# A change to a kernel

A Trainium2 kernel in Tile. Each change is traced through the code before it is run; then its result is given, and at the end why.

## The inputs

From the reference program:

~~~python
D_MODEL = 1024
BATCH = 1
SEQ = 512
DEPTH = 2
HEAD_DIM = 64
BLOCK = 128
LRU_WIDTH = D_MODEL // 2
LRU_BLOCKS = 8
LRU_BLOCK = LRU_WIDTH // LRU_BLOCKS
CONV_WIDTH = 4
LRU_C = 8.0
FOX_HEADS = (D_MODEL // 2) // HEAD_DIM
DIL_HEADS = (D_MODEL // 2) // HEAD_DIM
DIL_PATTERN = ((128, 1), (512, 4), (2048, 16))
SWA_Q_HEADS = (D_MODEL // 2) // HEAD_DIM
SWA_KV_HEADS = 2
SWA_WINDOW = 128
MEM_LEN = 256
XA_HEADS = 4
XA_HEAD_DIM = D_MODEL // XA_HEADS
D_FF = 4 * D_MODEL
ROPE_THETA = 10000.0
EPS = 1e-6
N_EVEN = (DEPTH + 1) // 2
N_ODD = DEPTH // 2
FOX_W = FOX_HEADS * HEAD_DIM
DIL_W = DIL_HEADS * HEAD_DIM
SWA_QW = SWA_Q_HEADS * HEAD_DIM
SWA_KW = SWA_KV_HEADS * HEAD_DIM
AB_IN = 2 * LRU_WIDTH + 3 * FOX_W + FOX_HEADS
AB_MIX = LRU_WIDTH + FOX_W
CD_IN = 3 * DIL_W + SWA_QW + 2 * SWA_KW
CD_MIX = DIL_W + SWA_QW
kernel_name = "hybrid_rglru_fox_dilated_swa_trunk"
_drawn_inputs = setup_inputs
def setup_inputs(seed: int = 0) -> dict:
    key = jax.random.key(seed)
    ks = iter(jax.random.split(key, 40))
    f32 = jnp.float32
    def nrm(shape, scale):
        return scale * jax.random.normal(next(ks), shape, f32)
    def gain(shape):
        return 1.0 + 0.05 * jax.random.normal(next(ks), shape, f32)
    a8 = jax.random.uniform(next(ks), (N_EVEN, LRU_WIDTH), f32, 0.9, 0.999)
    a0 = a8 ** (1.0 / LRU_C)
    lru_lambda = jnp.log(a0) - jnp.log1p(-a0)
    return {
        "x": nrm((BATCH, SEQ, D_MODEL), 1.0),
        "mem": nrm((BATCH, MEM_LEN, D_MODEL), 1.0),
        "ab_norm": gain((N_EVEN, D_MODEL)),
        "ab_w_in": nrm((N_EVEN, D_MODEL, AB_IN), D_MODEL ** -0.5),
        "ab_conv_w": nrm((N_EVEN, CONV_WIDTH, LRU_WIDTH), CONV_WIDTH ** -0.5),
        "ab_conv_b": nrm((N_EVEN, LRU_WIDTH), 0.05),
        "lru_w_a": nrm((N_EVEN, LRU_BLOCKS, LRU_BLOCK, LRU_BLOCK), LRU_BLOCK ** -0.5),
        "lru_b_a": nrm((N_EVEN, LRU_WIDTH), 0.05),
        "lru_w_i": nrm((N_EVEN, LRU_BLOCKS, LRU_BLOCK, LRU_BLOCK), LRU_BLOCK ** -0.5),
        "lru_b_i": nrm((N_EVEN, LRU_WIDTH), 0.05),
        "lru_lambda": lru_lambda,
        "fox_b_f": jax.random.uniform(next(ks), (N_EVEN, FOX_HEADS), f32, 1.0, 4.0),
        "ab_w_out": nrm((N_EVEN, AB_MIX, D_MODEL), AB_MIX ** -0.5),
        "cd_norm": gain((N_ODD, D_MODEL)),
        "cd_w_in": nrm((N_ODD, D_MODEL, CD_IN), D_MODEL ** -0.5),
        "cd_sink": nrm((N_ODD, SWA_Q_HEADS), 0.5),
        "cd_w_out": nrm((N_ODD, CD_MIX, D_MODEL), CD_MIX ** -0.5),
        "xa_norm": gain((DEPTH, D_MODEL)),
        "xa_mem_norm": gain((DEPTH, D_MODEL)),
        "xa_w_q": nrm((DEPTH, D_MODEL, D_MODEL), D_MODEL ** -0.5),
        "xa_w_kv": nrm((DEPTH, D_MODEL, 2 * D_MODEL), D_MODEL ** -0.5),
        "xa_w_o": nrm((DEPTH, D_MODEL, D_MODEL), D_MODEL ** -0.5),
        "mlp_norm": gain((DEPTH, D_MODEL)),
        "mlp_w_up": nrm((DEPTH, D_MODEL, D_FF), D_MODEL ** -0.5),
        "mlp_w_down": nrm((DEPTH, D_FF, D_MODEL), D_FF ** -0.5),
        "final_norm": gain((D_MODEL,)),
    }
def setup_inputs(seed=0):
    import zlib
    import numpy as np
    out = dict(_drawn_inputs(seed))
    spreads = {}
    factors = {'lru_b_a': 8.0,
     'lru_b_i': 8.0,
     'cd_norm': 4.137,
     'cd_sink': 37.099,
     'xa_norm': 8.0,
     'xa_mem_norm': 5.948}
    for name, (base, spread) in spreads.items():
        noise = np.random.default_rng([zlib.crc32(name.encode()), seed]).standard_normal(out[name].shape)
        drawn = base * np.exp(spread * noise) if base else spread * noise
        out[name] = __import__('jax').numpy.asarray(drawn.astype(out[name].dtype))
    for name, factor in factors.items():
        out[name] = (out[name] * factor).astype(out[name].dtype)
    return out
~~~

## The kernel

This version passes the check below. Parts that the changes do not touch are left out, as marked.

~~~python
import math
from contextlib import ExitStack
import numpy as np
import concourse.bass as bass
import concourse.tile as tile
from concourse import mybir
F32 = mybir.dt.float32
F32R = mybir.dt.float32r
BF16 = mybir.dt.bfloat16
AF = mybir.ActivationFunctionType
ALU = mybir.AluOpType
AX = mybir.AxisListType
PSUM = bass.MemoryType.PSUM
S = 512
D = 1024
MEM = 256
EPS = 1e-6
NEG = -1e30
# ... lines 19 to 28 left out
def build(ctx, tc, a):
    nc = tc.nc
    V, A, G, T, SY = nc.vector, nc.scalar, nc.gpsimd, nc.tensor, nc.sync
    cst = ctx.enter_context(tc.tile_pool(name="cst", bufs=1))
    big = ctx.enter_context(tc.tile_pool(name="big", bufs=1))
    wp = ctx.enter_context(tc.tile_pool(name="wp", bufs=3))
    wk = ctx.enter_context(tc.tile_pool(name="wk", bufs=1))
# ... lines 36 to 39 left out
    BUFS = {"hgh": 8, "hgl": 8, "acth": 8, "actl": 8, "qkh": 4, "qkl": 4, "vh": 4, "vl": 4,
            "kv": 8, "pth": 4, "ptl": 4}
    cnt = [0]
    def t2k(tag, dt=F32, shape=None):
        cnt[0] += 1
        return wk.tile(shape or [128, 512], dt, tag=tag, name=f"{tag}_{cnt[0]}", bufs=BUFS[tag])
    def pmm():
        cnt[0] += 1
        return psm.tile([128, 512], F32, tag="mm", name=f"mm_{cnt[0]}", bufs=3)
    def psc():
        cnt[0] += 1
        return pss.tile([128, 512], F32, tag="s", name=f"s_{cnt[0]}", bufs=2)
    def ptr():
        cnt[0] += 1
        return pst.tile([128, 512], F32, tag="t", name=f"t_{cnt[0]}", bufs=2)
    def ppv():
        cnt[0] += 1
        return pst.tile([128, 512], F32, tag="pv", name=f"pv_{cnt[0]}", bufs=1)
    def small(w, tag="sm", bufs=6, dt=F32):
        cnt[0] += 1
        return sm.tile([128, w], dt, tag=f"{tag}{w}", name=f"{tag}_{cnt[0]}", bufs=bufs)
    par = cst.tile([128, NPAR], F32, name="par")
    SY.dma_start(out=par, in_=a["par"])
    def col(name, i):
# ... lines 64 to 96 stand in the diff
            V.tensor_tensor(out=lo, in0=src, in1=hi.bitcast(F32), op=ALU.subtract)
        else:
            A.activation(out=hi, in_=src, func=AF.Copy, scale=scale)
            V.scalar_tensor_tensor(out=lo, in0=src, scalar=scale, in1=hi.bitcast(F32),
                                   op0=ALU.mult, op1=ALU.subtract)
# ... lines 102 to 112 stand in the diff
                SY.dma_start(out=raw, in_=src)
                hi_lo(h, lo, raw)
        return h, lo
    def mm3(ps, wh, wl, xh, xl, start, stop):
# ... lines 117 to 126 stand in the diff
                h, lo = st["w"]
# ... lines 128 to 139 stand in the diff
                    st["ps"] = pmm()
                h, lo = st["w"]
                x = xs[k0 + k]
# ... lines 143 to 154 stand in the diff
                    st["w"] = [c.rearrange("p (k m) -> p k m", k=2) for c in chunk(srcs[kk])]
                h, lo = st["w"]
                k = 2 * kk + k2
                for b in range(nb):
                    c = slice(b * 128, (b + 1) * 128)
                    xh, xl = xs[k][0][:, c], xs[k][1][:, c]
                    T.matmul(st["ps"][b], lhsT=xh, rhs=h[:, k2, :], start=k == 0, stop=False)
                    T.matmul(st["ps"][b], lhsT=xh, rhs=lo[:, k2, :], start=False, stop=False)
                    T.matmul(st["ps"][b], lhsT=xl, rhs=h[:, k2, :], start=False, stop=k == 7)
                if k == 7:
                    for b in range(nb):
# ... lines 166 to 173 stand in the diff
        return h, lo
    class Stats:
        def __init__(self, nb=4):
            cnt[0] += 1
            self.nb, self.n, self.i = nb, nb * 128, cnt[0]
            self.ssq = wk.tile([128, S], F32, tag="ssq", name=f"ssq_{self.i}", bufs=1)[:, :self.n]
        def add(self, e, src, eng=G):
            n = self.n
            if e == 0:
                A.activation(out=self.ssq, in_=src, func=AF.Square)
            elif e < 7:
                q = wk.tile([128, S], F32, tag="sq", name=f"sq_{self.i}_{e}", bufs=2)[:, :n]
                A.activation(out=q, in_=src, func=AF.Square)
                eng.tensor_tensor(out=self.ssq, in0=self.ssq, in1=q, op=ALU.add)
                if e == 6:
                    self.a = (t2k("kv", F32R)[:, :n], t2k("kv", F32R)[:, :n])
                    hi_lo(self.a[0], self.a[1], self.ssq)
            else:
                self.b = (t2k("kv", F32R)[:, :n], t2k("kv", F32R)[:, :n])
                A.activation(out=self.b[0], in_=src, func=AF.Square)
                q = wk.tile([128, S], F32, tag="sq", name=f"sq_{self.i}_{e}", bufs=2)[:, :n]
                V.tensor_tensor(out=q, in0=src, in1=src, op=ALU.mult)
                V.tensor_tensor(out=self.b[1], in0=q, in1=self.b[0].bitcast(F32), op=ALU.subtract)
        def rstd(self):
            nb = self.nb
# ... lines 199 to 212 left out
    def spread(r, nb=4):
        ps = ptr()
# ... lines 215 to 218 left out
    Rt = cst.tile([128, S], F32, name="Rt")
    def log1p_of(out, e, w, tag):
        d = small(w, tag=tag)
        V.tensor_scalar(out=d, in0=e, scalar1=2.0, scalar2=None, op0=ALU.add)
        V.reciprocal(out=d, in_=d)
        V.tensor_tensor(out=d, in0=d, in1=e, op=ALU.mult)
        d2 = small(w, tag=tag)
        V.tensor_tensor(out=d2, in0=d, in1=d, op=ALU.mult)
        acc = small(w, tag=tag)
        V.tensor_scalar(out=acc, in0=d2, scalar1=1.0 / 17, scalar2=1.0 / 15, op0=ALU.mult, op1=ALU.add)
# ... lines 229 to 231 left out
        V.tensor_tensor(out=acc, in0=acc, in1=d, op=ALU.mult)
        V.tensor_scalar(out=out, in0=acc, scalar1=2.0, scalar2=None, op0=ALU.mult)
    def abs_of(out, z, w, tag):
        V.tensor_scalar(out=out, in0=z, scalar1=-1.0, scalar2=None, op0=ALU.mult)
        V.tensor_tensor(out=out, in0=out, in1=z, op=ALU.max)
    def soft(p, i, ps, bias, dens, sink=None):
        w = bias.shape[1]
        nm = small(1, tag="nm")
        V.tensor_tensor_reduce(out=p, in0=ps[:, :w], in1=bias, scale=-0.125,
                               scalar=3.0e38 if sink is None else sink[1],
                               op0=ALU.add, op1=ALU.min, accum_out=nm)
        A.activation(out=p, in_=p, func=AF.Exp, scale=-1.0, bias=nm, accum_out=dens[:, i:i + 1])
        if sink is not None:
            es = small(1, tag="es")
            A.activation(out=es, in_=sink[0], func=AF.Exp, bias=nm)
            V.tensor_tensor(out=dens[:, i:i + 1], in0=dens[:, i:i + 1], in1=es, op=ALU.add)
        V.reciprocal(out=dens[:, i:i + 1], in_=dens[:, i:i + 1])
        G.tensor_scalar(out=p, in0=p, scalar1=dens[:, i:i + 1], scalar2=1.0, op0=ALU.mult, op1=ALU.mult)
    def to_pt(blocks, n):
        ps = ptr()
        for src, c in blocks:
            T.transpose(ps[:, c:c + 128], src, ident)
        h, lo = t2k("pth", F32R), t2k("ptl", F32R)
        hi_lo(h[:, :n], lo[:, :n], ps[:, :n])
        return h, lo
    def evac_half(y, r0, ps):
        A.activation(out=y[0][r0:r0 + 64, :], in_=ps[r0:r0 + 64, :], func=AF.Copy)
# ... lines 259 to 265 stand in the diff
            self.w = [128 * (i + 1 - self.k0[i]) for i in range(4)]
            self.off = [sum(self.w[:i]) for i in range(4)]
        def score(self, i):
            if i == 3:
                cnt[0] += 1
                self.P = wk.tile([128, 1280], F32, tag="p", name=f"p_{cnt[0]}", bufs=2)
                self.den = small(4, tag="den", bufs=4)
                self.bias_of = self.bias()
            q, k = self.qk()
            rows = slice(64 * self.hh, 64 * self.hh + 64)
            w, ks = self.w[i], slice(self.k0[i] * 128, self.k0[i] * 128 + self.w[i])
            ps = psc()
            qc = slice(i * 128, (i + 1) * 128)
            mm3(ps[:, :w], q[0][rows, qc], q[1][rows, qc], k[0][rows, ks], k[1][rows, ks], True, self.mask is None)
            if self.mask is not None:
                T.matmul(ps[:, w - 128:w], lhsT=self.mask()[0], rhs=self.mask()[1], start=False, stop=True)
            soft(self.P[:, self.off[i]:self.off[i] + w], i, ps, self.bias_of(i), self.den, self.sink)
        def tr(self, j):
            if j == 3:
                self.pt = {}
            iq = range(j, min(4, j + 2) if self.window else 4)
            bl = []
            for i in iq:
                c = self.off[i] + (j - self.k0[i]) * 128
                bl.append((self.P[:, c:c + 128], (i - j) * 128))
            self.pt[j] = (*to_pt(bl, 128 * len(bl)), 128 * len(bl))
        def pv(self, j):
            if j == 3:
                self.po = ppv()
            h, lo, n = self.pt[j]
            v, c = self.vs()[j], self.vcol
            vh, vl = v[0][:, c:c + 128], v[1][:, c:c + 128]
            o = self.po[:, j * 128:j * 128 + n]
            kw = {"skip_group_check": True}
            T.matmul(o, lhsT=vh, rhs=h[:, :n], start=(j == 3), stop=False, **kw)
            T.matmul(o, lhsT=vh, rhs=lo[:, :n], start=False, stop=False, **kw)
            T.matmul(o, lhsT=vl, rhs=h[:, :n], start=False, stop=(j == 0), **kw)
            if j == 0:
# ... lines 304 to 319 stand in the diff
            return [t[0], t[1], p[0], t[2], p[1], t[3], p[2], p[3]]
    def add_h(e, ps):
        V.tensor_tensor(out=hT[:, e, :], in0=hT[:, e, :], in1=ps, op=ALU.add)
    def new_h(e, gname, gi, hg, st):
# ... lines 324 to 337 stand in the diff
        for e in range(8):
            hg.append(split_h(e, "ab_norm", e))
        sp4 = cst.tile([128, 4], F32, name="sp4")
        sp8 = cst.tile([128, 4], F32, name="sp8")
        def softplus():
            lam = par[:, _COLS["lam"]:_COLS["lam"] + 4]
            al = small(4, tag="lru")
            abs_of(al, lam, 4, "lru")
            el = small(4, tag="lru")
            A.activation(out=el, in_=al, func=AF.Exp, scale=-1.0)
# ... lines 348 to 354 left out
        psu, us, gates, rs_, is_, gs, ys = {}, {}, {}, {}, {}, {}, []
# ... lines 356 to 406 left out
            def f(ps):
                psu[b] = ps
# ... lines 409 to 447 left out
        identb = cst.tile([128, 128], BF16, name="identb")
        cmask = cst.tile([128, 128], BF16, name="cmask")
# ... lines 450 to 458 left out
        def f_sum():
# ... lines 460 to 464 left out
            for b in range(4):
                for i, part in enumerate(fx["lf"]):
                    T.matmul(ps[:8, b * 128:], lhsT=part[:, b * 8:(b + 1) * 8], rhs=tri[:, :S - b * 128],
                             start=(b == 0 and i == 0), stop=(b == 3 and i == 1))
            A.activation(out=ch[0:8, :], in_=ps[:8, :], func=AF.Copy, scale=-8.0)
            V.scalar_tensor_tensor(out=ch[32:40, :], in0=ps[:8, :], scalar=-8.0, in1=ch[0:8, :].bitcast(F32),
                                   op0=ALU.mult, op1=ALU.subtract)
        def bias(head):
            def f():
                ps = psc()
                T.matmul(ps, lhsT=sel[:, head:head + 1].to_broadcast([40, 128]), rhs=ch, start=True, stop=True)
                B = t2k("kv")
                A.activation(out=B, in_=ps, func=AF.Copy)
                return lambda i: B[:, :128 * (i + 1)]
            return f
        qks = {}
        def qk_proj(p):
            def after(c):
                def f(ps):
                    t = t2k("kv")
                    V.tensor_tensor(out=t, in0=ps, in1=Rt, op=ALU.mult)
                    x = (t2k("qkh", F32R), t2k("qkl", F32R))
# ... lines 487 to 493 stand in the diff
            st.add(e, hT[:, e, :], eng=V)
        run(u_proj(1))
        softplus()
        consts()
        st.rstd()
        A.activation(out=Rt, in_=spread(st.r), func=AF.Copy)
        conv(0)
        run(u_proj(2))
        conv(1)
        gate(0)
        run(u_proj(3))
# ... lines 505 to 507 left out
        run(proj(a["ab_w_in"][4], hg, lambda ps: gelu_in(0, ps)))
# ... lines 509 to 511 left out
        run(proj(a["ab_w_in"][5], hg, lambda ps: gelu_in(1, ps)))
        gate(3)
        run(proj(a["ab_w_in"][6], hg, lambda ps: gelu_in(2, ps)))
        run(proj(a["ab_w_in"][7], hg, lambda ps: gelu_in(3, ps)))
        recur()
        run(proj_v(a["ab_v"], hg, lambda: st.r, vs))
        f_sum()
        run(qk_proj(0))
        yb = []
        def y_of(p):
            def f():
                while len(yb) <= p:
# ... lines 524 to 531 stand in the diff
        out = []
        for e in range(4):
            m = t2k("kv")
            SY.dma_start(out=m.rearrange("p (k s) -> p k s", k=2),
                         in_=a["memT"][e * 256:(e + 1) * 256, :].rearrange("(k p) s -> p k s", p=128))
            out.append(m)
        return [out[e // 2][:, (e % 2) * MEM:(e % 2 + 1) * MEM] for e in range(8)]
    def mem_stats():
        st = Stats(nb=2)
# ... lines 541 to 543 left out
    def mem_parts(li):
        out = []
        for e, m in enumerate(mem_tiles()):
            if e % 2 == 0:
                h, lo = t2k("vh", F32R), t2k("vl", F32R)
            c = slice((e % 2) * MEM, (e % 2 + 1) * MEM)
            V.scalar_tensor_tensor(out=m, in0=m, scalar=col("xa_mem_norm", li * 8 + e), in1=Rm,
                                   op0=ALU.mult, op1=ALU.mult)
            hi_lo(h[:, c], lo[:, c], m)
            out.append((h[:, c], lo[:, c]))
        return out
    def cross(li, hg, st, mp):
# ... lines 556 to 562 stand in the diff
                    if d == 0:
# ... lines 564 to 576 stand in the diff
            V.tensor_scalar(out=sc["p"], in0=st.r, scalar1=1.0 / 16, scalar2=None, op0=ALU.mult)
            V.tensor_scalar(out=sc["n"], in0=st.r, scalar1=-1.0 / 16, scalar2=None, op0=ALU.mult)
        Ps, PTs = {}, {}
        def score(h, i2):
            def f():
                if i2 == 0:
                    cnt[0] += 1
                    Ps[h] = wk.tile([128, 1280], F32, tag="p", name=f"p_{cnt[0]}", bufs=2)
                (kh, kl), q = ks[h], qs[h]
                ps = psc()
                for i in (2 * i2, 2 * i2 + 1):
                    o = ps[:, (i % 2) * MEM:(i % 2 + 1) * MEM]
                    c = slice(i * 128, (i + 1) * 128)
                    for d in range(2):
                        kc = slice(d * MEM, (d + 1) * MEM)
# ... lines 592 to 596 left out
                for i in (2 * i2, 2 * i2 + 1):
                    c = slice((i % 2) * MEM, (i % 2 + 1) * MEM)
                    A.activation(out=Ps[h][:, i * MEM:(i + 1) * MEM], in_=ps[:, c], func=AF.Exp,
                                 scale=sc["p"][:, i:i + 1], bias=mx[:, i % 2:i % 2 + 1],
                                 accum_out=den[:, i % 2:i % 2 + 1])
                V.reciprocal(out=den, in_=den)
                for i in (2 * i2, 2 * i2 + 1):
                    p = Ps[h][:, i * MEM:(i + 1) * MEM]
                    V.tensor_scalar(out=p, in0=p, scalar1=den[:, i % 2:i % 2 + 1], scalar2=None, op0=ALU.mult)
            return f
        def tr(h, m):
            def f():
                PTs[h, m] = to_pt([(Ps[h][:, i * MEM + m * 128:i * MEM + (m + 1) * 128], i * 128)
                                   for i in range(4)], 512)
            return f
        def pv(h, d):
            def f():
                po = ppv()
                vc = slice((h % 2) * 256 + d * 128, (h % 2) * 256 + (d + 1) * 128)
                for m in range(2):
                    v = vv[h // 2][m]
                    mm3(po, v[0][:, vc], v[1][:, vc], PTs[h, m][0], PTs[h, m][1], m == 0, m == 1)
                o = (t2k("acth", F32R), t2k("actl", F32R))
                hi_lo(o[0], o[1], po)
# ... lines 621 to 648 stand in the diff
        def after_up(qd, f, hid):
            def fn(ps):
                r = t2k("kv")
                A.activation(out=r, in_=ps, func=AF.Relu)
                tg = ("acth", "actl") if qd % 2 == 0 else (("qkh", "qkl") if f < 4 else ("vh", "vl"))
                h, lo = t2k(tg[0], F32R), t2k(tg[1], F32R)
                A.activation(out=h, in_=r, func=AF.Square)
                V.tensor_tensor(out=r, in0=r, in1=r, op=ALU.mult)
                V.tensor_tensor(out=lo, in0=r, in1=h.bitcast(F32), op=ALU.subtract)
                hid.append((h, lo))
            return fn
        def after_down(qd, e):
            def fn(ps):
                t = t2k("kv")
                V.tensor_tensor(out=t, in0=ps, in1=Rt, op=ALU.mult)
                V.tensor_tensor(out=hT[:, e, :], in0=hT[:, e, :], in1=t, op=ALU.add)
                if qd == 3:
                    new_h(e, gname, gi, nhg, st)
            return fn
        for qd in range(4):
# ... lines 669 to 680 left out
    def mixer1(hg, st):
        cosR = cst.tile([128, S], F32, name="cosR")
        SY.dma_start(out=cosR, in_=a["cos"])
        sinR = cst.tile([128, S], F32, name="sinR")
        SY.dma_start(out=sinR, in_=a["sin"])
        dm = cst.tile([128, S], F32, tag="chdm", name="dm")
        SY.dma_start(out=dm, in_=a["dmask"])
        sw = cst.tile([128, 256], F32, name="sw")
        SY.dma_start(out=sw, in_=a["smask"])
        nsink = small(8, tag="sink", bufs=1)
        V.tensor_scalar(out=nsink, in0=par[:, _COLS["sink"]:_COLS["sink"] + 8], scalar1=-1.0, scalar2=None,
                        op0=ALU.mult)
        def tables():
            st.rstd()
            A.activation(out=Rt, in_=spread(st.r), func=AF.Copy)
            V.tensor_tensor(out=cosR, in0=cosR, in1=Rt, op=ALU.mult)
            V.tensor_tensor(out=sinR, in0=sinR, in1=Rt, op=ALU.mult)
        qk, raws = {}, {}
        def rope_raw(name):
            def f(ps):
                raw = t2k("kv")
                A.activation(out=raw, in_=ps, func=AF.Copy)
                swp = t2k("kv")
                for b in range(4):
                    o = b ^ 1
                    G.dma_start(out=swp[b * 32:(b + 1) * 32, :], in_=raw[o * 32:(o + 1) * 32, :])
                raws[name] = (raw, swp)
            return f
        def rope_fin(name):
            raw, swp = raws.pop(name)
            V.tensor_tensor(out=raw, in0=raw, in1=cosR, op=ALU.mult)
            V.tensor_tensor(out=swp, in0=swp, in1=sinR, op=ALU.mult)
            V.tensor_tensor(out=raw, in0=raw, in1=swp, op=ALU.add)
# ... lines 714 to 783 stand in the diff
        if li == 0:
# ... lines 785 to 802 stand in the diff
            A.activation(out=Rm, in_=spread(ms.r, nb=2)[:, :MEM], func=AF.Copy)
        mp = mem_parts(li)
        for x in wo[1:]:
            run(x)
        os_, last = cross(li, hg, st, mp)
        st, hg2 = Stats(), []
        def after_o(e):
            def f(ps):
# ... lines 811 to 819 stand in the diff
        st2 = Stats()
        hg = mlp(li, hg2, st, "cd_norm" if li == 0 else None, 0, st2)
        st = st2
    st.rstd()
    A.activation(out=Rt, in_=spread(st.r), func=AF.Copy)
    for e in range(8):
        V.scalar_tensor_tensor(out=hT[:, e, :], in0=hT[:, e, :], scalar=col("final_norm", e), in1=Rt,
                               op0=ALU.mult, op1=ALU.mult)
        SY.dma_start(out=a["out"][e * 128:(e + 1) * 128, :], in_=hT[:, e, :])
def _by_col(w):
    n = w.shape[1]
    return w.reshape(8, 128, n // 128, 128).transpose(2, 1, 0, 3).reshape(n // 128, 128, 1024)
def _by_row(w):
    return w.reshape(4, 2, 128, 512).transpose(0, 2, 1, 3).reshape(4, 128, 1024)
def _by_half(w):
    return w.reshape(2, 4, 128, 4, 2, 128).transpose(0, 3, 2, 4, 1, 5).reshape(8, 128, 1024)
def _cols(v):
    return np.asarray(v).reshape(-1, 128).T
def _consts():
# ... lines 839 to 847 left out
    d2 = 128 + q - np.arange(256)[None, :]
    smask = np.where((d2 >= 0) & (d2 <= 127), 0.0, NEG).astype(np.float32)
    cmask = np.where(q >= np.arange(128)[None, :], 0.0, NEG).astype(np.float32)
# ... lines 851 to 860 left out
def kernel(**x):
# ... lines 862 to 865 left out
    cd = x["cd_w_in"][0]
    order = np.concatenate([np.arange(h * 64, h * 64 + 64) for p in range(4) for h in (p, p + 4)])
    qd = cd[:, 1536:2048][:, order]
# ... lines 869 to 880 left out
    put("xa_norm", _cols(x["xa_norm"]))
# ... lines 882 to 889 left out
    put("b_f", np.broadcast_to(x["fox_b_f"], (128, 8)))
    put("sink", np.broadcast_to(x["cd_sink"], (128, 8)))
    arrays = {
        "xT": x["x"][0].T,
        "memT": x["mem"][0].T,
        "par": par,
        "lru_w": lru.reshape(128, 1024),
        "f_w": w_in[:, 2560:].reshape(8, 128, 8).transpose(1, 0, 2),
# ... lines 898 to 905 stand in the diff
        "xa_v": np.concatenate([_by_row(w[:, 1024 + 512 * i:1536 + 512 * i]) for w in x["xa_w_kv"] for i in range(2)]),
        "xa_w_o": np.concatenate([_by_col(w) for w in x["xa_w_o"]]),
        "mlp_up": np.concatenate([_by_col(w) for w in x["mlp_w_up"]]),
        "mlp_down": np.concatenate([_by_col(w[1024 * i:1024 * (i + 1)]) for w in x["mlp_w_down"] for i in range(4)]),
        **_consts(),
    }
    arrays = {f"in_{k}": np.ascontiguousarray(v) for k, v in arrays.items()}
# ... lines 913 to 916 left out
    aps["out"] = nc.dram_tensor("out_0", (D, S), F32, kind="ExternalOutput").ap()
    with tile.TileContext(nc) as tc, ExitStack() as ctx:
        build(ctx, tc, aps)
    r = run(nc, [arrays], core_ids=[0])
    return np.ascontiguousarray(r.results[0]["out_0"].T)[None]
~~~

## The check

Each version is built for the chip and then run in the instruction-level simulator with its race detector on. The run must end, and the outputs must be finite and agree with the reference within bounds. A version can fail by a data race, a semaphore race, a deadlock, NaN or inf, wrong values, a read of memory that it has not written, or a refusal by the build. The simulator fills memory that was never written with NaN and refuses most reads of bytes that still belong to an earlier tile. Tile gives a tile its slot at its first write; tiles of one tag take their slots in the order in which the code first writes them, while other ready work may be reordered; a deadlock over slots is found when the kernel is built. The race detector takes semaphore waits and drains, with what follows from them, as order. Queue order serves between TensorE's matmuls and transposes, except in the row-tile case below; on another engine it does not order a compute instruction's write after an earlier compute instruction's read, whatever the distance. It also counts as data races, when nothing orders them, two engines on one PSUM bank and 32-partition quadrant, reads included; two matmuls from different row tiles of one tiling mode into one bank and quadrant; and two Pool instructions in which different Q7 cores both read or both write the same 16 partitions, the cores being counted from each operand's start partition. A wait on an engine's compute instruction covers its earlier compute instructions. Most reads of SBUF or PSUM bytes last written under another tensor's name are refused, padding included.

## Change 1, to the kernel above

~~~diff
--- before.py
+++ after.py
@@ -64,33 +64,49 @@
         c = _COLS[name] + i
         return par[:, c:c + 1]
     hT = big.tile([128, 8, S], F32, name="hT")
+    started = []
     first = [wp.tile([128, 1024], F32, tag="wr", name="wr_first", bufs=2)]
     for e in range(8):
+        SY.dma_start(out=hT[:, e, :], in_=a["xT"][e * 128:(e + 1) * 128, :])
         if e in (0, 2):
             c = slice(e * 256, e * 256 + 512)
             SY.dma_start(out=first[0][:, c], in_=a["ab_w_in"][0][:, c])
-        SY.dma_start(out=hT[:, e, :], in_=a["xT"][e * 128:(e + 1) * 128, :])
     ident = cst.tile([128, 128], F32, name="ident")
     SY.dma_start(out=ident, in_=a["ident"])
     ones = cst.tile([128, 2], F32R, name="ones")
     G.memset(ones.bitcast(F32), 1.0)
+    ready, now = {}, [0.0]
+    def step(c, f, need=(), give=()):
+        return (c, f, need, give)
+    def emit(s):
+        c, f, need, give = s
+        now[0] = max([now[0], *(ready[x] for x in need)])
+        f()
+        now[0] += c
+        for x, late in give:
+            ready[x] = now[0] + late
     def run(steps):
-        for _, f in steps:
-            f()
-    def weave(*lists):
-        tot = [max(sum(c for c, _ in x), 1e-9) for x in lists]
+        for s in steps:
+            emit(s)
+    def merge(*lists):
+        tot = [max(sum(s[0] for s in x), 1e-9) for x in lists]
         at = [0] * len(lists)
         done = [0.0] * len(lists)
-        out = []
         while True:
             left = [i for i in range(len(lists)) if at[i] < len(lists[i])]
             if not left:
-                return out
-            i = min(left, key=lambda i: (done[i] + 0.5 * lists[i][at[i]][0]) / tot[i])
-            c, f = lists[i][at[i]]
+                return
+            when = {i: max([0.0, *(ready.get(x, 1e9) for x in lists[i][at[i]][2])]) for i in left}
+            can = [i for i in left if when[i] <= now[0]]
+            if can:
+                i = min(can, key=lambda i: (done[i] + 0.5 * lists[i][at[i]][0]) / tot[i])
+            else:
+                i = min(left, key=lambda i: when[i])
+                assert when[i] < 1e8, lists[i][at[i]][2]
+            s = lists[i][at[i]]
             at[i] += 1
-            done[i] += c
-            out.append((c, f))
+            done[i] += s[0]
+            emit(s)
     def hi_lo(hi, lo, src, scale=None):
         if scale is None:
             A.activation(out=hi, in_=src, func=AF.Copy)
@@ -102,11 +118,12 @@
     def chunk(src):
         cnt[0] += 1
         i = cnt[0]
-        with tc.high_priority(100):
-            raw = first.pop() if first else wp.tile([128, 1024], F32, tag="wr", name=f"wr_{i}", bufs=2)
+        with tc.high_priority(100 if started else 0):
+            raw = first.pop() if src is None else wp.tile([128, 1024], F32, tag="wr", name=f"wr_{i}", bufs=2)
             h = wp.tile([128, 1024], F32R, tag="wh", name=f"wh_{i}", bufs=3)
             lo = wp.tile([128, 1024], F32R, tag="wl", name=f"wl_{i}", bufs=3)
             if src is None:
+                started.append(1)
                 for c in (slice(0, 512), slice(512, 1024)):
                     hi_lo(h[:, c], lo[:, c], raw[:, c])
             else:
@@ -117,10 +134,10 @@
         T.matmul(ps, lhsT=wh, rhs=xh, start=start, stop=False)
         T.matmul(ps, lhsT=wh, rhs=xl, start=False, stop=False)
         T.matmul(ps, lhsT=wl, rhs=xh, start=False, stop=stop)
-    def proj(src, xs, after, n=S, ks=range(8)):
+    def proj(src, xs, after, n=S, ks=range(8), need=(), give=()):
         st = {}
-        def step(k):
-            def f():
+        def f(k):
+            def g():
                 if not st:
                     st["ps"] = pmm()[:, :n]
                     st["w"] = [c.rearrange("p (k m) -> p k m", k=8) for c in chunk(src)]
@@ -128,12 +145,12 @@
                 mm3(st["ps"], h[:, k, :], lo[:, k, :], xs[k][0], xs[k][1], k == ks[0], k == ks[-1])
                 if k == ks[-1]:
                     after(st["ps"])
-            return f
-        return [(0.65 * n / S, step(k)) for k in ks]
-    def proj2(src, xs, k0, afters):
+            return g
+        return [step(0.65 * n / S, f(k), need[k] if len(need) == 8 else need if k == ks[0] else (), give if k == ks[-1] else ()) for k in ks]
+    def proj2(src, xs, k0, afters, need=()):
         st = {}
-        def step(e, k):
-            def f():
+        def f(e, k):
+            def g():
                 if "w" not in st:
                     st["w"] = [c.rearrange("p (e k m) -> p e k m", e=2, k=4) for c in chunk(src)]
                 if k == 0:
@@ -143,12 +160,12 @@
                 mm3(st["ps"], h[:, e, k, :], lo[:, e, k, :], x[0], x[1], k == 0, k == 3)
                 if k == 3:
                     afters[e](st["ps"])
-            return f
-        return [(0.65, step(e, k)) for e in range(2) for k in range(4)]
-    def proj_v(srcs, xs, rstd, out, nb=4, tags=("vh", "vl")):
+            return g
+        return [step(0.65, f(e, k), need[k] if need else ()) for e in range(2) for k in range(4)]
+    def proj_v(srcs, xs, rstd, out, nb=4, tags=("vh", "vl"), give=()):
         st = {}
-        def step(kk, k2):
-            def f():
+        def f(kk, k2):
+            def g():
                 if not st:
                     st["ps"] = [pmm() for _ in range(min(nb, 3))] + [psc() for _ in range(nb - 3)]
                 if k2 == 0:
@@ -166,8 +183,8 @@
                         o = (t2k(tags[0], F32R), t2k(tags[1], F32R))
                         hi_lo(o[0], o[1], st["ps"][b], scale=None if rstd is None else rstd()[:, b:b + 1])
                         out.append(o)
-            return f
-        return [(0.65 * nb, step(kk, k2)) for kk in range(4) for k2 in range(2)]
+            return g
+        return [step(0.65 * nb, f(kk, k2), (), give if (kk, k2) == (3, 1) else ()) for kk in range(4) for k2 in range(2)]
     def split_h(e, gname, gi):
         h, lo = t2k("hgh", F32R), t2k("hgl", F32R)
         hi_lo(h, lo, hT[:, e, :], scale=col(gname, gi))
@@ -259,7 +276,9 @@
         V.tensor_tensor(out=y[1][r0:r0 + 64, :], in0=ps[r0:r0 + 64, :],
                         in1=y[0][r0:r0 + 64, :].bitcast(F32), op=ALU.subtract)
     class Head:
-        def __init__(self, hh, qk, vs, vcol, bias, y, mask_diag=None, window=False, sink=None):
+        def __init__(self, name, hh, qk, vs, vcol, bias, y, mask_diag=None, window=False, sink=None, need_s=(),
+                     need_v=(), give_s=(), give_y=()):
+            self.name, self.need_s, self.need_v, self.give_s, self.give_y = name, need_s, need_v, give_s, give_y
             self.hh, self.qk, self.vs, self.vcol, self.bias, self.y = hh, qk, vs, vcol, bias, y
             self.mask, self.window, self.sink = mask_diag, window, sink
             self.k0 = [max(0, i - 1) if window else 0 for i in range(4)]
@@ -304,16 +323,19 @@
                 evac_half(self.y(), 64 * self.hh, self.po)
         def steps(self, prev):
             c = 3 / 2400.0
-            s = [(self.w[i] * c, lambda i=i: self.score(i)) for i in (3, 2, 1, 0)]
+            s = [step(self.w[i] * c, lambda i=i: self.score(i), self.need_s if i == 3 else (),
+                      [(("P", self.name, i), 4.0), *(self.give_s if i == 0 else ())]) for i in (3, 2, 1, 0)]
             if prev is None:
                 return s
             t, p = prev.out_steps()
             return [t[0], s[0], t[1], p[0], s[1], t[2], p[1], s[2], t[3], p[2], s[3], p[3]]
         def out_steps(self):
             c = 3 / 2400.0
-            n = [128 * min(4 - j, 2 if self.window else 4) for j in range(4)]
-            t = [(n[j] / 128 * 0.11, lambda j=j: self.tr(j)) for j in (3, 2, 1, 0)]
-            p = [(n[j] * c, lambda j=j: self.pv(j)) for j in (3, 2, 1, 0)]
+            iq = [range(j, min(4, j + 2) if self.window else 4) for j in range(4)]
+            t = [step(len(iq[j]) * 0.11, lambda j=j: self.tr(j), [("P", self.name, i) for i in iq[j]],
+                      [(("T", self.name, j), 2.0)]) for j in (3, 2, 1, 0)]
+            p = [step(len(iq[j]) * 128 * c, lambda j=j: self.pv(j), [("T", self.name, j), *self.need_v],
+                      self.give_y if j == 0 else ()) for j in (3, 2, 1, 0)]
             return t, p
         def tail(self):
             t, p = self.out_steps()
@@ -324,14 +346,15 @@
         if gname is not None:
             hg.append(split_h(e, gname, gi + e))
         st.add(e, hT[:, e, :])
-    def out_half(src, ys, half, then=None):
+    def out_half(src, ys, half, then=None, need=()):
         def after(e):
             def f(ps):
                 add_h(e, ps)
                 if then is not None:
                     then(e)
             return f
-        return [proj2(src[half * 4 + e2], ys, 4 * half, (after(2 * e2), after(2 * e2 + 1))) for e2 in range(4)]
+        return [proj2(src[half * 4 + e2], ys, 4 * half, (after(2 * e2), after(2 * e2 + 1)), need)
+                for e2 in range(4)]
     def mixer0():
         st = Stats()
         hg = []
@@ -487,7 +510,9 @@
                     hi_lo(x[0], x[1], t)
                     qks.setdefault(p, []).append(x)
                 return f
-            return [*proj(a["ab_w_in"][8 + p], hg, after(0)), *proj(a["ab_w_in"][12 + p], hg, after(1))]
+            need = [("S", p - 2)] if p >= 2 else ()
+            return [*proj(a["ab_w_in"][8 + p], hg, after(0), need=need, give=[(("q", p), 3.0)]),
+                    *proj(a["ab_w_in"][12 + p], hg, after(1), give=[(("k", p), 3.0)])]
         vs = []
         run(proj(None, hg, stash(0)))
         for e in range(8):
@@ -524,8 +549,9 @@
                     yb.append((t2k("acth", F32R), t2k("actl", F32R)))
                 return yb[p]
             return f
-        heads = [Head(h % 2, lambda p=h // 2: qks[p], lambda: vs, 128 * (h // 2), bias(h), y_of(h // 2),
-                      mask_diag=lambda: (identb, cmask)) for h in range(8)]
+        heads = [Head(h, h % 2, lambda p=h // 2: qks[p], lambda: vs, 128 * (h // 2), bias(h), y_of(h // 2),
+                      mask_diag=lambda: (identb, cmask), need_s=[("q", h // 2), ("k", h // 2)],
+                      give_s=[(("S", h // 2), 0.5)], give_y=[(("y", h), 2.0)]) for h in range(8)]
         return heads, ys, yb, qk_proj
     Rm = cst.tile([128, MEM], F32, name="Rm")
     def mem_tiles():
@@ -556,7 +582,7 @@
         vv, ks, qs, sc, os_ = {0: [], 1: []}, {}, {}, {}, []
         def v_proj(hp):
             return proj_v(a["xa_v"][(li * 2 + hp) * 4:(li * 2 + hp) * 4 + 4], mp, None, vv[hp], nb=2,
-                          tags=("kv", "kv") if hp == 0 else ("pth", "ptl"))
+                          tags=("kv", "kv") if hp == 0 else ("pth", "ptl"), give=[(("xv", hp), 2.5)])
         def k_proj(h):
             def after(d):
                 def f(ps):
@@ -564,13 +590,15 @@
                         ks[h] = (t2k("kv", F32R), t2k("kv", F32R))
                     hi_lo(ks[h][0][:, d * MEM:(d + 1) * MEM], ks[h][1][:, d * MEM:(d + 1) * MEM], ps)
                 return f
-            return [x for d in range(2) for x in proj(a["xa_k"][li * 8 + 2 * h + d], mp, after(d), n=MEM)]
+            return [x for d in range(2) for x in proj(a["xa_k"][li * 8 + 2 * h + d], mp, after(d), n=MEM,
+                                                      give=[(("xk", h, d), 2.0)])]
         def q_proj(h):
             def after(ps):
                 q = (t2k("qkh", F32R), t2k("qkl", F32R))
                 hi_lo(q[0], q[1], ps)
                 qs.setdefault(h, []).append(q)
-            return [x for d in range(2) for x in proj(a["xa_q"][li * 8 + 2 * h + d], hg, after)]
+            return [x for d in range(2) for x in proj(a["xa_q"][li * 8 + 2 * h + d], hg, after,
+                                                      give=[(("xq", h, d), 2.0)])]
         def scale():
             st.rstd()
             sc["p"], sc["n"] = small(4, tag="r16"), small(4, tag="r16")
@@ -621,28 +649,28 @@
                 os_.append(o)
             return f
         def sc_steps(h):
-            return [(1.28, score(h, 0)), (1.28, score(h, 1))]
+            need = [(x, h, d) for x in ("xk", "xq") for d in range(2)]
+            return [step(1.28, score(h, i), need, [(("xP", h, i), 4.0)]) for i in range(2)]
         def out_steps(h):
-            return [(0.45, tr(h, 0)), (0.45, tr(h, 1)), (1.28, pv(h, 0)), (1.28, pv(h, 1))]
-        def prep(h):
-            return [*k_proj(h), *(v_proj(h // 2) if h % 2 == 0 else []), *q_proj(h)]
+            return [*(step(0.45, tr(h, m), [("xP", h, 0), ("xP", h, 1)], [(("xT", h, m), 2.0)]) for m in range(2)),
+                    *(step(1.28, pv(h, d), [("xT", h, 0), ("xT", h, 1), ("xv", h // 2)], [(("xo", h, d), 2.0)])
+                      for d in range(2))]
+        for x in [k for k in ready if k[0] in ("xk", "xq", "xv", "xP", "xT", "xo")]:
+            del ready[x]
         run(k_proj(0))
         run(v_proj(0))
-        run([(0, scale)])
+        scale()
         run(q_proj(0))
-        run(k_proj(1))
-        for h in range(4):
-            s = sc_steps(h)
-            nxt = [] if h == 3 else [*(k_proj(h + 1) if h > 0 else []), *(v_proj(1) if h == 1 else []), *q_proj(h + 1)]
-            if h > 0:
-                pass
-            run(s)
+        att = sc_steps(0)
+        fill = k_proj(1)
+        for h in range(1, 4):
+            fill += q_proj(h)
             if h < 3:
-                n = len(nxt)
-                lead = [x for x in nxt[:n // 3]]
-                rest = nxt[n // 3:]
-                run(lead)
-                run(weave(out_steps(h), rest))
+                fill += [*(v_proj(1) if h == 1 else []), *k_proj(h + 1)]
+            o = out_steps(h - 1)
+            x = sc_steps(h)
+            att += [o[0], o[1], o[2], o[3], *x]
+        merge(att, fill)
         return os_, out_steps(3)
     def mlp(li, hg, st0, gname, gi, st):
         nhg = []
@@ -714,70 +742,72 @@
             h, lo = t2k("qkh", F32R), t2k("qkl", F32R)
             hi_lo(h, lo, raw)
             qk[name] = (h, lo)
-        def rope(c, name):
+        def rope(c, name, need=()):
+            fins.append(step(0.0, lambda: rope_fin(name), [("raw", name)], [(("qk", name), 3.0)]))
+            return proj(a["cd_w_in"][c], hg, rope_raw(name), need=need, give=[(("raw", name), 7.0)])
+        fins = []
+        vd, vc = [], {}
+        def v_proj(c, tags, dst):
+            st = {}
             def after(ps):
-                rope_raw(name)(ps)
-                rope_fin(name)
-            return proj(a["cd_w_in"][c], hg, after)
-        vs, vd = [], []
-        def v_feat(ps):
-            vT = t2k("kv")
-            V.tensor_tensor(out=vT, in0=ps, in1=Rt, op=ALU.mult)
-            vd.append(vT)
-        def v_tok():
-            vT = vd.pop()
-            ps = ptr()
-            for b in range(4):
-                T.transpose(ps[:, b * 128:(b + 1) * 128], vT[:, b * 128:(b + 1) * 128], ident)
-            vh, vl = t2k("vh", F32R), t2k("vl", F32R)
-            hi_lo(vh, vl, ps)
-            vd.extend((vh[:, b * 128:(b + 1) * 128], vl[:, b * 128:(b + 1) * 128]) for b in range(4))
-        ys = []
+                st["t"] = t2k("kv")
+                V.tensor_tensor(out=st["t"], in0=ps, in1=Rt, op=ALU.mult)
+            def tok():
+                ps = ptr()
+                for b in range(4):
+                    T.transpose(ps[:, b * 128:(b + 1) * 128], st["t"][:, b * 128:(b + 1) * 128], ident)
+                if tags is None:
+                    h, lo = (wk.tile([128, S], F32R, tag="sq", name=f"vd_{i}", bufs=2) for i in range(2))
+                else:
+                    h, lo = t2k(tags[0], F32R), t2k(tags[1], F32R)
+                hi_lo(h, lo, ps)
+                dst.extend((h[:, b * 128:(b + 1) * 128], lo[:, b * 128:(b + 1) * 128]) for b in range(4))
+            fins.append(step(0.45, tok, [("raw", c)], [(("v", c), 2.5)]))
+            return proj(a["cd_w_in"][c], hg, after, give=[(("raw", c), 2.0)])
+        ys = {}
         def y_of(p):
             def f():
-                while len(ys) <= p:
-                    ys.append((t2k("acth", F32R), t2k("actl", F32R)))
+                if p not in ys:
+                    ys[p] = (t2k("acth", F32R), t2k("actl", F32R))
                 return ys[p]
             return f
-        run(proj(a["cd_w_in"][0], hg, rope_raw("q0")))
-        run(proj(a["cd_w_in"][4], hg, rope_raw("k0")))
-        tables()
-        rope_fin("q0")
-        rope_fin("k0")
-        run(proj_v(a["cd_v"], hg, lambda: st.r, vs))
-        dil = [Head(h % 2, lambda p=h // 2: (qk[f"q{p}"], qk[f"k{p}"]), lambda: vs, 128 * (h // 2),
-                    lambda: lambda i: dm[:, (3 - i) * 128:], y_of(h // 2)) for h in range(8)]
-        swa = []
+        heads = []
         for p in range(4):
             for hh in range(2):
                 head = p + 4 * hh
-                swa.append(Head(hh, lambda p=p: (qk[f"d{p}"], qk["kd"]), lambda: vd, 0,
-                                lambda: lambda i: sw[:, 0 if i else 128:], y_of(4 + p), window=True,
-                                sink=(col("sink", head), nsink[:, head:head + 1])))
-        fill = [
-            [*rope(1, "q1"), *rope(5, "k1")],
-            [*rope(2, "q2"), *rope(6, "k2"), *proj(a["cd_w_in"][13], hg, v_feat)],
-            [*rope(3, "q3"), *rope(7, "k3")],
-            [*rope(12, "kd"), *rope(8, "d0")],
-        ]
-        prev = None
+                heads.append(Head((p, hh, "d"), hh, lambda p=p: (qk[f"d{p}"], qk["kd"]), lambda: vd, 0,
+                                  lambda: lambda i: sw[:, 0 if i else 128:], y_of(4 + p), window=True,
+                                  sink=(col("sink", head), nsink[:, head:head + 1]),
+                                  need_s=[("qk", f"d{p}"), ("qk", "kd")], need_v=[("v", 13)],
+                                  give_s=[(("S", f"d{p}"), 0.5)], give_y=[(("y", 4 + p), 2.0)]))
+        for h in range(8):
+            p = h // 2
+            heads.append(Head((h, "c"), h % 2, lambda p=p: (qk[f"q{p}"], qk[f"k{p}"]), lambda p=p: vc[p], 0,
+                              lambda: lambda i: dm[:, (3 - i) * 128:], y_of(p),
+                              need_s=[("qk", f"q{p}"), ("qk", f"k{p}")], need_v=[("v", 14 + p)],
+                              give_s=[(("S", f"c{p}"), 0.5)], give_y=[(("y", p), 2.0)]))
+        att, prev = [], None
+        for h in heads:
+            att += h.steps(prev)
+            prev = h
+        wo = out_half(a["cd_w_out"], ys, 1, need=[[("y", 4 + k)] for k in range(4)])
         for p in range(4):
-            c0 = dil[2 * p].steps(prev)
-            c1 = dil[2 * p + 1].steps(dil[2 * p])
-            prev = dil[2 * p + 1]
-            run(weave([*c0, *c1], fill[p]))
-        wo = out_half(a["cd_w_out"], ys, 0)
-        for p in range(4):
-            c0 = swa[2 * p].steps(prev)
-            if p == 0:
-                c0.append((0.45, v_tok))
-            c1 = swa[2 * p + 1].steps(swa[2 * p])
-            prev = swa[2 * p + 1]
-            if p == 0:
-                run(weave([*c0, *c1], [*rope(9, "d1"), *wo[0]]))
-            else:
-                run(weave([*c0, *c1], [*(rope(9 + p, f"d{p + 1}") if p < 3 else []), *wo[p]]))
-        run(prev.tail())
+            vc[p] = []
+        def q(p, *need):
+            return rope(p, f"q{p}", [("S", x) for x in need])
+        def k(p, *need):
+            return rope(4 + p, f"k{p}", [("S", x) for x in need])
+        def v(p):
+            return v_proj(14 + p, ("vh", "vl"), vc[p])
+        def d(p, *need):
+            return rope(8 + p, f"d{p}", [("S", x) for x in need])
+        kd = rope(12, "kd")
+        lead = [*kd, *d(0), *v_proj(13, None, vd), *d(1)]
+        lead.insert(12, step(0.5, tables))
+        fill = [*v(0), *d(2), *v(1), *d(3, "d0"), *q(0, "d1"), *k(0, "d2"), *v(2), *q(1, "d3"), *k(1, "d3"), *wo[0],
+                *q(2, "c0"), *k(2, "c0"), *v(3), *q(3, "c1"), *k(3, "c1"), *wo[1], *wo[2], *wo[3]]
+        merge(lead, fins[:1])
+        merge([*att, *prev.tail()], fill, fins[1:])
         return ys
     for li in range(2):
         w_out = a["ab_w_out" if li == 0 else "cd_w_out"]
@@ -785,18 +815,17 @@
             heads, ya, yb, qk_proj = mixer0()
             prev = None
             wo = out_half(w_out, ya, 0)
-            fill = [qk_proj(1), [*qk_proj(2), *wo[0]], [*qk_proj(3), *wo[1]], [*wo[2], *wo[3]]]
-            for p in range(4):
-                c = [*heads[2 * p].steps(prev), *heads[2 * p + 1].steps(heads[2 * p])]
-                prev = heads[2 * p + 1]
-                run(weave(c, fill[p]))
-            run(prev.tail())
+            att = []
+            for h in heads:
+                att += h.steps(prev)
+                prev = h
+            merge([*att, *prev.tail()], [*qk_proj(1), *wo[0], *qk_proj(2), *wo[1], *qk_proj(3), *wo[2], *wo[3]])
             ys = [*ya, *yb]
             ms = mem_stats()
         else:
             ys = mixer1(hg, st)
         st, hg = Stats(), []
-        wo = out_half(w_out, ys, 1, lambda e: new_h(e, "xa_norm", li * 8, hg, st))
+        wo = out_half(w_out, ys, 1 - li, lambda e: new_h(e, "xa_norm", li * 8, hg, st))
         run(wo[0])
         if li == 0:
             ms.rstd()
@@ -811,9 +840,9 @@
                 add_h(e, ps)
                 new_h(e, "mlp_norm", li * 8, hg2, st)
             return f
-        wo = [proj(a["xa_w_o"][li * 8 + e], os_, after_o(e)) for e in range(8)]
-        run(wo[0][:6])
-        run(weave(last, wo[1][:6]))
+        need = [[("xo", k // 2, k % 2)] for k in range(8)]
+        wo = [proj(a["xa_w_o"][li * 8 + e], os_, after_o(e), need=need) for e in range(8)]
+        merge(last, [*wo[0][:6], *wo[1][:6]])
         run([*wo[0][6:], *wo[1][6:]])
         for e in range(2, 8):
             run(wo[e])
@@ -898,8 +927,7 @@
         "ab_w_in": _by_col(w_in[:, :2048]),
         "ab_v": _by_row(w_in[:, 2048:2560]),
         "ab_w_out": _by_half(x["ab_w_out"][0]),
-        "cd_w_in": _by_col(np.concatenate([cd[:, :1024], qd, cd[:, 2048:]], 1)),
-        "cd_v": _by_row(cd[:, 1024:1536]),
+        "cd_w_in": _by_col(np.concatenate([cd[:, :1024], qd, cd[:, 2048:], cd[:, 1024:1536]], 1)),
         "cd_w_out": _by_half(cd_out),
         "xa_q": np.concatenate([_by_col(w) for w in x["xa_w_q"]]),
         "xa_k": np.concatenate([_by_col(w[:, :1024]) for w in x["xa_w_kv"]]),
~~~

### Trace

1. The hunks in diff order.
- `hT` loads move before the `wr_first` loads. `started` gates the priority in `chunk`. `merge`, with the dict `ready` and clock `now`, replaces `weave`.
- `proj`, `proj2`, `proj_v` gain `need` and `give`. `Head` gains a name and keys; `steps` and `out_steps` give ("P",…) and ("T",…).
- `out_half` passes `need`. Layer 0 heads give `("y", h)`, and `qk_proj` needs `("S", p - 2)`.
- `cross`: one `merge` with ("x…") keys; old ones are deleted first.
- `mixer1`: window heads first, V projected by columns 13 to 17, `vd` in tag "sq" (bufs 2), `fins` as a third list, `wo` now half 1 with needs `("y", 4 + k)`.
- Layer loop and host: `1 - li`, `cd_w_in` extended, `cd_v` dropped.

2. Start. `first.pop() if src is None` is met by the single `proj(None, hg, stash(0))`. The slices e=0 and e=2 cover 0:512 and 512:1024. Closed.

3. Host layout. Are the columns right? 1024 columns make blocks 0-7, qd makes 8-11, `cd[:, 2048:]` (width 256) makes 12-13, V makes 14-17. `rope(12,"kd")`, `v_proj(13…)` and `v_proj(14 + p…)` agree. Vcol 0 with one V tile per pair agrees with heads 2p and 2p+1.

4. Tag "sq". `vd` holds both slots. The half-1 `wo` in `mixer1` has no `then`, so no `Stats.add` asks for "sq" before the window heads finish. Closed. Tag "qkh" (4): kd, d0, d1, d2 fill it; d3 takes d0's slot, q0 d1's, k0 d2's, q1 and k1 those of kd and d3. No accessor of an old tile needs the new one.

5. `tables` against `rope_fin("kd")`. `tables` sits after 12 lead steps (7.8 units); `("raw","kd")` is ready at 5.2+7=12.2. The order is right.

6. Are the keys in `ready` fresh in layer 1? ("raw",…), ("qk",…), ("v",…), ("S","d0") and the tuple head names are. `("y", 4 + k)` is not: layer 0 set it by `give_y=[(("y", h), 2.0)]` for h 0 to 7, and only keys beginning with x are deleted, in `cross`. So `ready.get(x, 1e9)` finds an old time far below `now`, and `wo[0]` does not wait for the window outputs. Does another gate hold it? Before it in `fill` stand q1 and k1, needing ("S","d3"). That key is given when head (3,0,"d") runs score 0, which is before `ys[7]` has its second half, written by head (3,1,"d") at `pv(0)`. The emission order must be counted.

7. Totals in the last `merge`: att is 8·3.01+8·4.3=58.5; fill is 18·5.2=93.6; `fins[1:]` is 5·0.45=2.25, since rope fins cost 0. The choice is the least (done+c/2)/tot among those that can go. Fins keys: d0 0, v13 0.1, d1 0.2, v0 0.3, d2 0.4, v1 0.5, then d3, q0 and k0 at 0.6. The fill position of `wo[0]` is 46.8 to 52.0, ratios 0.50 to 0.556, below 0.6. So q0's and k0's fins go before `wo[0]` only if att and fill are both blocked at a moment when they are ready.

8. First trips (t=0 at the start). Fin d0 goes, giving qk d0 at 3. Fill takes 5 steps, head (0,0) scores by 4.37, fill runs to 7.62. t3, s3, t2 follow; p3 needs ("v",13). Fill reaches 9.1 (key above 0.1) and fin v13 goes at 10.87. Head (0,1) ends its steps at 18.23, fill at 13.65. Head (1,0) waits for fin d1 at key 0.2; fill goes to 18.85, fin d1 at 23.54. Fill ends d3 at 20.8 (t=25.49), then blocks on ("S","d1"). Fins v0, d2, v1 go; raw d3 is ready only at 32.49.

9. Middle. Head (1,0) gives S d1 at 30.92. Fill does q0 in the gaps and ends it at 26.0, t=39.13, so raw q0 is ready at 46.13. k0 is blocked on S d2. In the gap at 40.10 both are blocked, and fin d3 goes. Q0's fin cannot: S d2 opens at 45.24, before 46.13. From there fill can always go. Head (2,1) ends at about 53 with fill at about 30.5. In head (3,0), k0 ends at t=54.30, fill is at about 33.8 when score 0 comes between 58 and 59, and S d3 opens 0.5 later. Fill needs 36.4 before it would ask for that key, so it never blocks on it. The margin is about 2.6 units of fill, four steps.

10. Onward. Head (3,1) runs its scores together with the outputs of head (3,0), so `y_of(7)` creates `ys[7]` and `evac_half` writes rows 0:64. Att is near ratio 0.38, fill near 0.41. Head (0,"c") comes next: t of (3,1) goes, then its first score needs ("qk","q0"), whose fin has not been emitted. Att blocks, with all four `pv` of (3,1,"d") behind that score. Fill can go: rest of q1, k1, then `wo[0]` because its y keys are stale. Its keys stay at or below about 0.552, under the 0.6 of fin q0. Only at q2, on ("S","c0"), does fill block and fin q0 go.

11. What `wo[0]` reads: `x = xs[k0 + k]` with k0=4, k=3 is `ys[7]`, and `mm3` takes all 128 partitions of `x[0]` and `x[1]`. Rows 64:128 are written only by `evac_half(self.y(), 64 * self.hh, self.po)` of (3,1,"d"), emitted later. Dependencies follow emission order, so the matmul gets no wait on that write. The slot is one of the 8 of "acth"/"actl", used earlier by other tiles. The bytes were never written under this name.

12. The remaining places. `cross` deletes its keys, so its needs are fresh. In layer 0 the heads' keys are first uses, and `wo` reads `ya`, complete before the merge. In the last `merge`, ("xo", h, d) for h<3 is set by att, and h=3 comes from `last`. No fault there.

13. Weighing. The step 6 reuse of `("y", …)` turns into a read of the unwritten half of `ys[7]` by the emission order of steps 9 and 10, which is fixed when the Python runs. The hand count has a few steps of margin, so some doubt remains that the fins went early. If it holds, the simulator should refuse that matmul's read, since the half tile was never written under its name.

Verdict before the run: it reads memory that it has not written, or goes out of bounds (chance of passing: 10 in 100).

### Result

The version read memory that it had not written, or went out of bounds.

~~~text
RuntimeError: Attempt to read data for sbuf tensor acth_1198_7346 (id: 1199) accessed memory that's potentially conflicting with
  - acth_795_5070 (line 45, 
~~~

## Trying a fix

Steps 6, 10 and 11 found it: the refused read is of `acth_1198_7346`, likely `ys[7]`, over bytes of `acth_795_5070` (message cut there). Fresh names alone would fall short: both heads of a pair give `("y", 4 + p)`, the first too early. One key per head supplies both halves.

~~~diff
--- before.py
+++ after.py
@@ -780,5 +780,5 @@
                                   sink=(col("sink", head), nsink[:, head:head + 1]),
                                   need_s=[("qk", f"d{p}"), ("qk", "kd")], need_v=[("v", 13)],
-                                  give_s=[(("S", f"d{p}"), 0.5)], give_y=[(("y", 4 + p), 2.0)]))
+                                  give_s=[(("S", f"d{p}"), 0.5)], give_y=[(("yd", p, hh), 2.0)]))
         for h in range(8):
             p = h // 2
@@ -791,5 +791,5 @@
             att += h.steps(prev)
             prev = h
-        wo = out_half(a["cd_w_out"], ys, 1, need=[[("y", 4 + k)] for k in range(4)])
+        wo = out_half(a["cd_w_out"], ys, 1, need=[[("yd", k, hh) for hh in range(2)] for k in range(4)])
         for p in range(4):
             vc[p] = []
~~~

The k=3 step of `wo[0]` now follows both `evac_half` calls on `ys[7]`. While it waits, the fins of q0 and k0 can go and free the attention list, so the merge cannot lock. Up to nine "kv" tiles stand open before those fins, as in the failing order, which built. The "S" keys also come from the first head, but they only pace slot reuse, which Tile orders itself. The changed emission order leaves some doubt over slots. Chance of passing: 85 in 100.

The patched version passed the check.

The run confirms the two lines together; neither was run alone, and the patched version was not run on a chip. The patch cures the fault: `wo[0]` loses only its run ahead of `("yd", 3, 1)`. "Steps 6, 10 and 11 found it" is partly false: none of them names the early give. The need on hh 0 adds nothing, as hh 1 ends later; giving y only from the second head, with layer 0's gives dropped, would also serve.

## Why change 1 failed

The rule is the check's own: for most reads, the bytes must have been last written under the tensor's name. Dependencies follow emission order, so a reader must be emitted after the last write of the bytes that it reads; a key alone secures this only if it is given after that write.

The failing need was met by the time that head (3,0,"d") gave after writing rows 0:64, since `give_y=[(("y", 4 + p), 2.0)]` stood on both heads of a pair. Layer 0's `give_y=[(("y", h), 2.0)]` had left the same key in `ready`, so either line alone would admit the read.

Before the change, `wo[0]` read the first-half tiles of the dilated heads. It was woven with the first two window heads, and `out_steps` of the last dilated head stood in those lists too. Keys did not exist.

By the code, the matmul was issued ahead of the write it needs, so a chip would use stale rows (not run).

The trace in hindsight. The outcome and the read tile were right, the operative key only partly. Step 10 decided it. Its words "because its y keys are stale" are false: by then the layer 1 window heads had overwritten all four keys, and `pv(0)` of (3,0,"d") had given `("y", 7)` a fresh time after half the tile. Step 6 is false in the same way where it says that `ready.get(x, 1e9)` finds an old time. Step 13's "The step 6 reuse … turns into a read" repeats that. The stale value would admit the read only without the early give. No step noticed that both heads of a pair give one key. Step 1 is loose where it says that all three projections gain `need` and `give`: `proj2` gains only `need`, and `proj_v` only `give`. The totals 58.5, 93.6, 2.25 and the times recounted, up to 45.24, agree. The result settles step 13's doubt that the fins went early.

To carry over. Where a hand-made schedule releases readers by keys, check that the keys a reader needs, taken together, can be met only after the last write of all the bytes that it reads, and that none of them still holds a time from an earlier layer.
